# Reordering of the first attention head's start-up: input splits, projections of three token groups, RMS sums and bias-table work

A Trainium2 kernel in Tile, reviewed for correctness before it was run.

## The reference

~~~python
import math
import jax, jax.numpy as jnp
from jax import lax
import numpy as np
D_MODEL = 1024
BATCH = 1
SEQ = 1024
DEPTH = 1
N_META = 16
D_MIX = D_MODEL
EPS = 1e-6
DIFF_HEADS = 4
DIFF_QK_DIM = 64
DIFF_V_DIM = 2 * DIFF_QK_DIM
DIFF_WIDTH = DIFF_HEADS * DIFF_V_DIM
ATTN_BLOCK = 128
REL_BUCKETS = 32
REL_MAX_DIST = 128
HGRN_HEADS = 4
HGRN_EXPAND = 128
HGRN_WIDTH = D_MIX - DIFF_WIDTH
HGRN_HEAD_V = HGRN_WIDTH // HGRN_HEADS
HGRN_KDIM = HGRN_HEADS * HGRN_EXPAND
HGRN_CHUNK = 16
COL_SIZES = [DIFF_HEADS * 2 * DIFF_QK_DIM,
             DIFF_HEADS * 2 * DIFF_QK_DIM,
             DIFF_WIDTH,
             HGRN_KDIM,
             HGRN_KDIM,
             HGRN_WIDTH,
             HGRN_WIDTH]
IN_COLS = sum(COL_SIZES)
SPLITS = [int(s) for s in np.cumsum(COL_SIZES)[:-1]]
D_FF = 2816
CONV_WIDTH = 3
kernel_name = "hymba_diffattn_hgrn2_convffn_layer"
def rmsnorm(x, g):
    xf = x.astype(jnp.float32)
    y = xf * lax.rsqrt(jnp.mean(xf * xf, axis=-1, keepdims=True) + EPS)
    return (y * g.astype(jnp.float32)).astype(x.dtype)
def rel_bucket(dist):
    n = jnp.maximum(dist, 0)
    max_exact = REL_BUCKETS // 2
    nf = jnp.maximum(n, 1).astype(jnp.float32)
    large = max_exact + (jnp.log(nf / max_exact) / math.log(REL_MAX_DIST / max_exact)
                         * (REL_BUCKETS - max_exact)).astype(jnp.int32)
    large = jnp.minimum(large, REL_BUCKETS - 1)
    return jnp.where(n < max_exact, n, large)
def diff_attention(q, k, v, lam_vecs, subln, rel_table, lam_init):
    B, L, _ = q.shape
    nblk = -(-L // ATTN_BLOCK)
    Lp = nblk * ATTN_BLOCK
    pad = Lp - L
    f32 = jnp.float32
    lv = lam_vecs.astype(f32)
    lam = jnp.exp(jnp.sum(lv[0] * lv[1])) - jnp.exp(jnp.sum(lv[2] * lv[3])) + lam_init
    qh = q.reshape(B, L, DIFF_HEADS, 2, DIFF_QK_DIM).transpose(0, 2, 3, 1, 4)
    kh = k.reshape(B, L, DIFF_HEADS, 2, DIFF_QK_DIM).transpose(0, 2, 3, 1, 4)
    vh = v.reshape(B, L, DIFF_HEADS, DIFF_V_DIM).transpose(0, 2, 1, 3)
    qh = jnp.pad(qh, ((0, 0), (0, 0), (0, 0), (0, pad), (0, 0)))
    kh = jnp.pad(kh, ((0, 0), (0, 0), (0, 0), (0, pad), (0, 0)))
    vh = jnp.pad(vh, ((0, 0), (0, 0), (0, pad), (0, 0))).astype(f32)
    qb = jnp.moveaxis(qh.reshape(B, DIFF_HEADS, 2, nblk, ATTN_BLOCK, DIFF_QK_DIM), 3, 0)
    k_pos = jnp.arange(Lp)
    scale = DIFF_QK_DIM ** -0.5
    def block(args):
        i, qblk = args
        q_pos = i * ATTN_BLOCK + jnp.arange(ATTN_BLOCK)
        dist = q_pos[:, None] - k_pos[None, :]
        bias = jnp.moveaxis(rel_table.astype(f32)[rel_bucket(dist)], -1, 0)
        s = jnp.einsum('bhmqd,bhmkd->bhmqk', qblk, kh).astype(f32) * scale + bias[None, :, None]
        s = jnp.where(dist >= 0, s, -jnp.inf)
        p = jax.nn.softmax(s, axis=-1)
        attn = p[:, :, 0] - lam * p[:, :, 1]
        return jnp.einsum('bhqk,bhkd->bhqd', attn, vh)
    o = lax.map(block, (jnp.arange(nblk), qb))
    o = jnp.moveaxis(o, 0, 2).reshape(B, DIFF_HEADS, Lp, DIFF_V_DIM)[:, :, :L]
    o = rmsnorm(o, subln) * (1.0 - lam_init)
    return o.transpose(0, 2, 1, 3).reshape(B, L, DIFF_WIDTH).astype(v.dtype)
def hgrn2(q, f_logit, i_in, g, lb, gnorm):
    B, L, _ = q.shape
    nC = L // HGRN_CHUNK
    f32 = jnp.float32
    f = lb + (1.0 - lb) * jax.nn.sigmoid(f_logit.astype(f32))
    log_f = jnp.log(f)
    kk = 1.0 - f
    def to_chunks(t, d):
        t = t.astype(f32).reshape(B, nC, HGRN_CHUNK, HGRN_HEADS, d)
        return jnp.transpose(t, (1, 0, 3, 2, 4))
    qc = to_chunks(q, HGRN_EXPAND) * (HGRN_EXPAND ** -0.5)
    kc = to_chunks(kk, HGRN_EXPAND)
    gc = to_chunks(log_f, HGRN_EXPAND)
    vc = to_chunks(i_in, HGRN_HEAD_V)
    causal = jnp.tril(jnp.ones((HGRN_CHUNK, HGRN_CHUNK), dtype=bool))
    def step(S, inp):
        qh, kh, vh, gh = inp
        G = jnp.cumsum(gh, axis=2)
        o_inter = jnp.einsum('bhtk,bhkv->bhtv', qh * jnp.exp(G), S)
        diff = G[:, :, :, None, :] - G[:, :, None, :, :]
        decay = jnp.exp(jnp.where(causal[:, :, None], diff, -jnp.inf))
        A = jnp.einsum('bhtk,bhsk,bhtsk->bhts', qh, kh, decay)
        o = o_inter + jnp.einsum('bhts,bhsv->bhtv', A, vh)
        G_last = G[:, :, -1]
        S_new = jnp.exp(G_last)[..., None] * S + jnp.einsum(
            'bhsk,bhsv->bhkv', kh * jnp.exp(G_last[:, :, None] - G), vh)
        return S_new, o
    S0 = jnp.zeros((B, HGRN_HEADS, HGRN_EXPAND, HGRN_HEAD_V), f32)
    _, o = lax.scan(step, S0, (qc, kc, vc, gc))
    o = jnp.transpose(o, (1, 0, 3, 2, 4)).reshape(B, L, HGRN_HEADS, HGRN_HEAD_V)
    gate = jax.nn.silu(g.astype(f32).reshape(B, L, HGRN_HEADS, HGRN_HEAD_V))
    o = rmsnorm(o, gnorm) * gate
    return o.reshape(B, L, HGRN_WIDTH).astype(q.dtype)
def conv_ffn(a, w_up, conv_w, conv_b, w_down):
    u = a @ w_up
    C = u.shape[-1]
    u = lax.conv_general_dilated(
        u, conv_w[:, None, :].astype(u.dtype), window_strides=(1,),
        padding=[(CONV_WIDTH - 1, 0)], dimension_numbers=('NWC', 'WIO', 'NWC'),
        feature_group_count=C) + conv_b
    gate, up = jnp.split(u, 2, axis=-1)
    return (jax.nn.gelu(gate, approximate=True) * up) @ w_down
def setup_inputs(seed: int = 0) -> dict:
    key = jax.random.key(seed)
    ks = jax.random.split(key, 17)
    f32 = jnp.float32
    def nrm(k, shape, s):
        return jax.random.normal(k, shape, f32) * s
    def gain(k, shape):
        return 1.0 + 0.02 * jax.random.normal(k, shape, f32)
    return {
        "x": nrm(ks[0], (BATCH, SEQ, D_MODEL), 1.0),
        "meta_tokens": nrm(ks[1], (N_META, D_MODEL), 1.0),
        "rel_bias_table": nrm(ks[2], (REL_BUCKETS, DIFF_HEADS), 0.5),
        "hgrn_lb_logits": nrm(ks[3], (DEPTH + 1, HGRN_KDIM), 0.1),
        "ln_mix_pre": gain(ks[4], (DEPTH, D_MODEL)),
        "ln_mix_post": gain(ks[5], (DEPTH, D_MODEL)),
        "w_in": nrm(ks[6], (DEPTH, D_MODEL, IN_COLS), D_MODEL ** -0.5),
        "diff_lambda": nrm(ks[7], (DEPTH, 4, DIFF_QK_DIM), 0.1),
        "diff_subln": gain(ks[8], (DEPTH, DIFF_V_DIM)),
        "hgrn_gnorm": gain(ks[9], (DEPTH, HGRN_HEAD_V)),
        "w_out": nrm(ks[10], (DEPTH, D_MIX, D_MODEL), D_MIX ** -0.5),
        "ln_ffn_pre": gain(ks[11], (DEPTH, D_MODEL)),
        "ln_ffn_post": gain(ks[12], (DEPTH, D_MODEL)),
        "w_ffn_up": nrm(ks[13], (DEPTH, D_MODEL, 2 * D_FF), D_MODEL ** -0.5),
        "ffn_conv_w": nrm(ks[14], (DEPTH, CONV_WIDTH, 2 * D_FF), CONV_WIDTH ** -0.5),
        "ffn_conv_b": nrm(ks[15], (DEPTH, 2 * D_FF), 0.01),
        "w_ffn_down": nrm(ks[16], (DEPTH, D_FF, D_MODEL), D_FF ** -0.5),
    }
def reference(x, meta_tokens, rel_bias_table, hgrn_lb_logits, ln_mix_pre, ln_mix_post,
              w_in, diff_lambda, diff_subln, hgrn_gnorm, w_out, ln_ffn_pre, ln_ffn_post,
              w_ffn_up, ffn_conv_w, ffn_conv_b, w_ffn_down):
    B = x.shape[0]
    meta = jnp.broadcast_to(meta_tokens[None].astype(x.dtype), (B, N_META, D_MODEL))
    h = jnp.concatenate([meta, x], axis=1)
    lb_all = jnp.cumsum(jax.nn.softmax(hgrn_lb_logits.astype(jnp.float32), axis=0), axis=0)
    for l in range(DEPTH):
        a = rmsnorm(h, ln_mix_pre[l])
        proj = a @ w_in[l]
        dq, dk, dv, hq, hf, hi, hg = jnp.split(proj, SPLITS, axis=-1)
        lam_init = 0.8 - 0.6 * math.exp(-0.3 * l)
        y_diff = diff_attention(dq, dk, dv, diff_lambda[l], diff_subln[l], rel_bias_table, lam_init)
        y_hgrn = hgrn2(hq, hf, hi, hg, lb_all[l], hgrn_gnorm[l])
        mix = jnp.concatenate([y_diff, y_hgrn], axis=-1) @ w_out[l]
        h = h + rmsnorm(mix, ln_mix_post[l])
        a = rmsnorm(h, ln_ffn_pre[l])
        y = conv_ffn(a, w_ffn_up[l], ffn_conv_w[l], ffn_conv_b[l], w_ffn_down[l])
        h = h + rmsnorm(y, ln_ffn_post[l])
    return h[:, N_META:, :]
_drawn_inputs = setup_inputs
def setup_inputs(seed=0):
    import zlib
    import numpy as np
    out = dict(_drawn_inputs(seed))
    spreads = {}
    factors = {'ln_mix_post': 3.299,
     'diff_subln': 4.154,
     'hgrn_gnorm': 5.17,
     'ln_ffn_pre': 3.39,
     'ln_ffn_post': 4.999,
     'ffn_conv_b': 6.939}
    for name, (base, spread) in spreads.items():
        noise = np.random.default_rng([zlib.crc32(name.encode()), seed]).standard_normal(out[name].shape)
        drawn = base * np.exp(spread * noise) if base else spread * noise
        out[name] = __import__('jax').numpy.asarray(drawn.astype(out[name].dtype))
    for name, factor in factors.items():
        out[name] = (out[name] * factor).astype(out[name].dtype)
    return out
~~~

## The kernel before

This version passed the check below.

Parts that the change does not touch are left out, as marked.

~~~python
import math
from contextlib import ExitStack, nullcontext
import concourse.bass as bass
import concourse.tile as tile
from concourse import mybir
from concourse._compat import with_exitstack
from concourse.masks import make_identity
F32 = mybir.dt.float32
F32R = mybir.dt.float32r
U8 = mybir.dt.uint8
AF = mybir.ActivationFunctionType
ALU = mybir.AluOpType
AX = mybir.AxisListType
PSUM = bass.MemoryType.PSUM
P = 128
META = 16
SEQ = 1024
L = META + SEQ
D = 1024
KD = D // P
DFF = 2816
NF = DFF // P
HEADS = 4
NBLK = 9
EPS = 1e-6
BIG = 9.0e18
NEG = -3.0e38
GROUPS = [(0, 3), (3, 6), (6, 9)]
WN = [258, 256]
C0 = [0, 514]
FA, FH, FO = 840, 800, 740
WR = 4
# ... lines 33 to 38 left out
class Ordered:
    def __init__(self, tc, engine, state):
        self.tc, self.engine, self.state = tc, engine, state
    def __getattr__(self, name):
# ... lines 43 to 46 left out
        return issue
def interleave(dense, sides, fill, lead=0):
    sides = list(sides)
    live = True
    def feed(budget):
        nonlocal live
        while live and budget > 0:
            c = next(dense, False)
            if c is False:
                live = False
# ... lines 57 to 61 left out
    while sides:
        for s in list(sides):
            c = next(s, False)
            if c is False:
                sides.remove(s)
# ... lines 67 to 70 left out
def layer_kernel(ctx: ExitStack, tc: tile.TileContext, x, meta, xt, table, lbl, gpre, gpost, win,
# ... lines 72 to 74 left out
    V, A = Ordered(tc, nc.vector, state), Ordered(tc, nc.scalar, state)
    G = Ordered(tc, nc.gpsimd, state)
    T, SY = nc.tensor, nc.sync
    def pool(name, bufs, side="left", space=None):
        kw = {"side": side} if space is None else {"space": space}
        cm = tc.tile_pool(name=name, bufs=bufs, reuse_waits="tile", **kw)
# ... lines 81 to 91 left out
    def const(shape, name, dt=F32):
        return cp.tile(shape, dt, tag=name, name=name)
# ... lines 94 to 110 left out
    hsc = dp.tile([SEQ, D], F32, tag="hsc", name="hsc")
    gsc = dp.tile([DFF, SEQ], F32, tag="gsc", name="gsc")
    tsc = dp.tile([4, DFF // 2, 512], F32, tag="tsc", name="tsc")
    msc = dp.tile([NBLK, P, 2, KD * P], F32, tag="msc", name="msc")
    rsc = dp.tile([HEADS, P * 384], F32, tag="rsc", name="rsc")
    def ps_in(name):
        return pp.tile([P, 512], F32, tag="ip", name=name, bufs=deep["ip"])
    def ps_m(name):
        return pp.tile([P, 512], F32, tag="m", name=name, bufs=deep["m"])
    def ps_s(name):
        return pp.tile([P, 2, 512], F32, tag="S", name=name)
# ... lines 122 to 128 left out
    def load_split(src, name, where=None, bufs=4):
        raw = wp.tile([P, 512], F32, tag="wr", name=f"wr_{name}", bufs=WR)
        hi = (where or wp).tile([P, 512], F32R, tag="wh", name=f"wh_{name}", bufs=bufs)
        lo = (where or wp).tile([P, 512], F32R, tag="wl", name=f"wl_{name}", bufs=bufs)
# ... lines 133 to 139 left out
    MIX = {"X0": 2064, "X1": 2176, "X2": 2080}
    def mix_tile(tag, dt, name):
        return mxp.tile([P, MIX[tag]], dt, tag=tag, name=name)
    def gap(where, name, n):
        where.tile([P, n // 4], F32, tag=name, name=name, bufs=1)
    def long_tile(name):
        return mix_tile("X0", F32, name)
    def parts_tile(name):
        return mxp.tile([P, 2, 384], F32R, tag="ms", name=f"ms{name}", bufs=2)
# ... lines 149 to 155 left out
    ahi, alo = (atp.tile([P, KD, P * NBLK], F32R, tag=t, name=t) for t in ("ahi", "alo"))
# ... lines 157 to 182 left out
    def load_m(m, name, where=None, bufs=4):
        return [load_split(win[m][:, 512 * c: 512 * (c + 1)], f"{name}_{c}", where, bufs) for c in range(2)]
    def proj_group(g, parts, name, evac):
        b0, b1 = GROUPS[g]
        t0, t1 = start(b0), start(b1 - 1) + P
        n = t1 - t0
        pt = ps_in(f"pi_{name}_{g}")
        for k in range(KD):
            yield from proj_step(pt[:, :n], parts, k, t0, t1, lambda: evac(g, b0, b1, t0, t1, pt[:, :n]))
    def proj_step(pt, parts, k, t0, t1, evac):
        cost = max(115.0, 0.42 * (t1 - t0))
        hi, lo = parts[k // 4]
        s = slice(P * (k % 4), P * (k % 4 + 1))
        ts = slice(place(t0), place(t0) + t1 - t0)
# ... lines 197 to 201 left out
        if k == KD - 1:
            evac()
        yield cost
    gcol = zp.tile([P, KD], F32, tag="gcol", name="gcol", bufs=1)
    ones = zp.tile([P, P], F32, tag="ones", name="ones", bufs=1)
# ... lines 207 to 209 left out
    for g, (b0, b1) in enumerate(GROUPS):
        w = KD * (start(b1 - 1) + P - start(b0))
        raw = mix_tile("X1", F32, "xr0") if g == 0 else zp.tile([P, w], F32, tag=f"xr{g}", name=f"xr{g}", bufs=1)
# ... lines 213 to 219 left out
    def xs_(g):
        t0, t1 = span(g)
        return slice(place(t0), place(t0) + t1 - t0)
    def x_hi(g, k):
        return A.mul(ahi[:, k, xs_(g)], xr[g][:, k], gcol[:, k:k + 1])
    def x_lo(g, k):
        return V.scalar_tensor_tensor(alo[:, k, xs_(g)], xr[g][:, k], gcol[:, k:k + 1], ahi[:, k, xs_(g)].bitcast(F32), ALU.mult, ALU.subtract)
    def x_squares(g, k0, k1):
        A.activation(xr[g][:, k0:k1], xr[g][:, k0:k1], AF.Square)
    def x_sum(g):
        t0, t1 = span(g)
        sq = zp.tile([P, 384], F32, tag="sq", name=f"sq{g}", bufs=2)[:, :t1 - t0]
        V.tensor_reduce(sq, xr[g].rearrange("p k t -> p t k"), axis=AX.X, op=ALU.add)
        return sq
    def x_rstd(g, sq):
        t0, t1 = span(g)
        pt = ps_m(f"prs{g}")[:, :t1 - t0]
        T.matmul(pt, ones, sq, start=True, stop=True)
        return rstd_of(rs[:, t0:t1], pt, D)
    def smalls():
        lg = zp.tile([P, 2, HEADS], F32, tag="lg", name="lg", bufs=1)
# ... lines 241 to 246 left out
        lmx = zp.tile([P, HEADS], F32, tag="lmx", name="lmx", bufs=1)
# ... lines 248 to 256 left out
    def lam_terms():
        lv = zp.tile([P, 4, 64], F32, tag="lv", name="lv", bufs=1)
        SY.dma_start(lv, lamv.to_broadcast([P, 256]))
        le = zp.tile([P, 2], F32, tag="le", name="le", bufs=1)
# ... lines 261 to 266 left out
    def bias_tables():
        oh = zp.tile([64, 384], F32R, tag="oh", name="oh", bufs=1)
        raw = zp.tile([P, 384], F32, tag="rb", name="ohr", bufs=1)[:64]
        tb = zp.tile([64, HEADS], F32, tag="tb", name="tb", bufs=1)
# ... lines 271 to 273 left out
        tbb = zp.tile([64, HEADS, P], F32R, tag="tbb", name="tbb", bufs=1)
# ... lines 275 to 278 left out
        for h in range(HEADS):
            pt = ps_m(f"pb{h}")
            T.matmul(pt[:, :384], tbb[:, h], oh, start=True, stop=True)
            rb = zp.tile([P, 384], F32, tag="rb", name=f"rb{h}", bufs=1)
# ... lines 283 to 312 left out
    def hgrn_in(h):
        t = {
            "f": hp.tile([P, L], F32, tag="f", name=f"f{h}"),
            "kr": hp.tile([P, L], F32, tag="kr", name=f"kr{h}"),
            "vn": hp.tile([P, NBLK, P], F32, tag="vn", name=f"vn{h}"),
# ... lines 318 to 329 left out
        def ev_i(g, b0, b1, t0, t1, pt):
            ht = hp.tile([P, 384], F32, tag="ht", name=f"ht{h}_{g}", bufs=3)
            V.tensor_tensor(ht[:, : t1 - t0], pt, rs[:, t0:t1], op=ALU.mult)
            late.append((t["vn"], ht, b0, b1, f"vh{h}_{g}"))
        def ev_g(g, b0, b1, t0, t1, pt):
            if g == 0:
                t["gate"] = hp.tile([P, L], F32, tag="gate", name=f"gate{h}")
            s = hp.tile([P, 384], F32, tag="sg", name=f"sg{h}_{g}")[:, : t1 - t0]
# ... lines 338 to 341 left out
        return t, [(16 + h, f"hf{h}", ev_f), (12 + h, f"hq{h}", ev_q), (20 + h, f"hi{h}", ev_i), (24 + h, f"hg{h}", ev_g)]
    def flush():
        while late:
            to_nat(*late.pop(0))
    def hgrn_head(t, done=None):
        h, f, kr, vn = t["h"], t["f"], t["kr"], t["vn"]
        big = range(1, NBLK)
        t1 = hp.tile([P, L // 2], F32, tag="tt", name=f"tt{h}")
        t2 = hp.tile([P, 384], F32, tag="ht", name=f"t2{h}", bufs=3)[:, : L // 4]
        tree = [f, t1, t2]
        a32 = hp.tile([P, 384], F32, tag="sg", name=f"a32{h}")[:, :256].rearrange("p (n c) -> p n c", n=8)
# ... lines 353 to 428 left out
        def chain(g):
# ... lines 430 to 432 left out
            kn = hp.tile([P, 3, P], F32, tag="ht", name=f"kn{nm}", bufs=3)
# ... lines 434 to 442 left out
            for c in range(nn):
                b = b0 + c
                ns = hp.tile([P, P], F32, tag="st", name=f"st{nm}_{c}", bufs=5)
# ... lines 446 to 451 left out
            po = ps_s(f"po{nm}")[:, 0]
            for c, b in enumerate(blks):
                vs = slice(c * P, (c + 1) * P)
                T.matmul(po[:, vs], am[:, b - 1 if b else 8], vn[:, b], start=True, stop=(b == 0))
# ... lines 456 to 461 left out
            tail = normed(4 + h, b0, po[:, : 3 * P].rearrange("p (n c) -> p n c", n=3), on, ss, P, 3, gn, nm, q(t0, t9), t["gate"][:, t0:t9])
            next(tail)
            yield
            if b1 == NBLK and done is None:
# ... lines 466 to 470 left out
        chains = [chain(g) for g in range(3)]
        for step in range(6):
            for g in range(3):
                if 0 <= step - g:
                    next(chains[g], None)
            yield 2.5
        for c in chains:
            for _ in c:
                yield 1
    def norm_tiles(nm):
        return (hp.tile([P, 3, P], F32, tag="on", name=f"on{nm}", bufs=2),
                hp.tile([P, 8], F32, tag="nss", name=f"nss{nm}", bufs=2))
    def normed(k, b0, src, on, ss, C, n, gain, nm, raw=None, gate=None):
# ... lines 484 to 492 left out
        W = start(b0 + n - 1) + rows(b0 + n - 1) - start(b0)
# ... lines 494 to 504 left out
        if b0 == 0:
            hl = [m0_7[:, l, 0] if k == KD - 1 else m0[:, 32 * l + 2 * k:32 * l + 2 * k + 2] for l in range(2)]
            halves(hl[0], hl[1], slice(META - 2, META))
        first = max(b0, 1)
        if b0 + n > first:
            w = P * (b0 + n - first)
            m = parts_tile(nm)
            halves(m[:, 0, :w], m[:, 1, :w], slice(W - w, W))
            parts_store(k, first, b0 + n, m, 0)
        yield 1
    kl = [ap_.tile([P, L], F32R, tag=f"kl{m}", name=f"kl{m}") for m in range(2)]
    for m in range(2):
        G.memset(kl[m][64 * (1 - m): 64 * (2 - m)].bitcast(F32), 0.0)
    az = [ap_.tile([P, P], F32, tag=f"az{m}", name=f"az{m}") for m in range(2)]
    def attn_in(h):
        qs = [ap_.tile([P, L], F32R, tag=f"q{m}", name=f"q{m}_{h}") for m in range(2)]
        ks = [ap_.tile([P, L], F32R, tag=f"k{m}", name=f"k{m}_{h}") for m in range(2)]
        vn = ap_.tile([P, NBLK, P], F32, tag="avn", name=f"avn{h}")
        G.memset(vn[:, 0], 0.0)
        rr = ap_.tile([P, 256], F32, tag="rr", name=f"rr{h}")
        own = [slice(0, 64), slice(64, 128)]
        oth = [slice(64, 128), slice(0, 64)]
        def scaled(nm, g, t0, t1, pt):
            vt = ap_.tile([P, 384], F32, tag="vt", name=f"{nm}{h}_{g}", bufs=3)[:, : t1 - t0]
# ... lines 529 to 550 left out
    def attn(h, tens):
# ... lines 552 to 554 left out
        def scores(i):
            r = rows(i)
            q0 = start(i)
            W = q0 + r
            nm = f"{h}_{i}"
            pb = ap_.tile([P, 2, L], F32, tag="pb", name=f"pb{nm}", bufs=2)
            st = ap_.tile([P, 12], F32, tag="st", name=f"ast{nm}", bufs=3)
# ... lines 562 to 568 left out
            if W <= 512:
                S = ps_s(f"S{nm}")
# ... lines 571 to 577 left out
            else:
                for m in range(2):
                    S = ps_s(f"S{nm}_{m}")
# ... lines 581 to 589 left out
                    else:
                        E = ps_s(f"E{nm}_{m}")[:, 0]
# ... lines 592 to 607 left out
        def values(i):
            r = rows(i)
            q0 = start(i)
            W = q0 + r
            nm = f"{h}_{i}"
            pb = pend.pop(i)
            pieces = [list(range(j, min(j + 4, i + 1))) for j in range(0, i + 1, 4)]
            ats = []
            for pi, blks in enumerate(pieces):
                pt = ps_m(f"pt{nm}_{pi}")
                at = ap_.tile([P, len(blks) if pi == 2 else 4, P], F32, tag=f"at{pi // 2}", name=f"at{nm}_{pi}", bufs=2 - pi // 2)
                for jj, j in enumerate(blks):
                    b = rows(j) if i == 0 else P
                    T.transpose(pt[:b, jj * r:(jj + 1) * r], pb[:r, 0, start(j):start(j) + b], ident[:r, :r])
                pv = pt.rearrange("p (j q) -> p j q", j=4)[:, :, :r] if r == P else None
                n0 = len(blks)
                if pi == 0:
                    A.copy(az[i % 2][:META, :r], pt[:META, :r])
                lo = 1 if pi == 0 else 0
                if n0 > lo:
                    (A.copy if pi % 2 and i != NBLK - 2 else V.tensor_copy)(at[:, lo:n0], pv[:, lo:n0])
                ats.append(at)
                yield 0.8 if i < 4 else 0.6
            pend["ats"] = ats, pieces
        def apply(i):
            r = rows(i)
            q0 = start(i)
            W = q0 + r
            nm = f"{h}_{i}"
            ats, pieces = pend.pop("ats")
            if "tail" in pend and i != 1:
                yield from pend.pop("tail")
            po = ps_m(f"pa{nm}")
            for pi, blks in enumerate(pieces):
                for jj, j in enumerate(blks):
                    w_ = ats[pi][:, jj] if j else az[i % 2]
                    T.matmul(po[:, :P], w_, vn[:, j], start=(j == 0), stop=(j == i))
            if i == 0 or i % 3 == (1 if i < 3 else 0):
                pend["on"] = norm_tiles(f"a{nm}") + (i,)
            on, ss, i0 = pend["on"]
            A.activation(on[:r, i - i0], po[:r, :P], AF.Square, accum_out=ss[:r, i - i0:i - i0 + 1])
            A.copy(on[:r, i - i0], po[:r, :P])
            s0 = pend.pop(("sum", i))
            V.scalar_tensor_tensor(ss[:r, 4 + i - i0:5 + i - i0], s0, EPS, s0, ALU.mult, ALU.mult)
            yield 1
            if i == 0 or i % 3 == 2:
                n = i - i0 + 1
                tail = normed(h, i0, on[:r, :n], on, ss, r, n, sub8, f"a{nm}")
                next(tail)
                pend["tail"] = tail
        yield from scores(0)
        yield from scores(1)
        yield 1.5
        yield from values(0)
        for i in range(NBLK):
            if i + 2 < NBLK:
                ahead = scores(i + 2)
                yield next(ahead)
            yield from apply(i)
            if i + 2 < NBLK:
                yield from ahead
            if i + 2 == NBLK:
                yield 2
            if i + 1 < NBLK:
                yield from values(i + 1)
        carry.append(pend.pop("tail"))
    def dense(tiles, preload=None, side=iter(())):
        parts = preload
        for idx, (m, name, evac) in enumerate(tiles):
            if parts is None:
                parts = load_m(m, name)
            nxt = load_m(tiles[idx + 1][0], tiles[idx + 1][1]) if idx + 1 < len(tiles) else None
            next(side, None)
            for g in range(3):
                for step, c in enumerate(proj_group(g, parts, name, evac)):
                    if step == (8 if idx or g else 14):
                        flush()
                    yield c
            parts = nxt
    t_a, tiles = attn_in(0)
    SY.dma_start(gcol, gpre)
    raw2 = mix_tile("X0", F32, "raw2")
    raws, parts = {}, [[None, None] for _ in range(3)]
    def load_raw(j, c):
        raws[j, c] = raw2[:, 512 * c:512 * c + 512] if j == 2 else wp.tile([P, 512], F32, tag="wr", name=f"wr_{tiles[j][1]}_{c}", bufs=WR)
        SY.dma_start(raws[j, c], win[tiles[j][0]][:, 512 * c: 512 * (c + 1)])
    for c in range(2):
        load_xt(0, 4 * c, 4 * c + 4)
        for j in range(2):
            load_raw(j, c)
    for c in range(2):
        load_raw(2, c)
    for g in (1, 2):
        for c in range(2):
            load_xt(g, 4 * c, 4 * c + 4)
    third = [ap_.tile([P, 4, 512], F32R, tag="pb", name=f"w3{c}", bufs=2) for c in range(2)]
    for c in range(2):
        for j in range(3):
            if j < 2:
                parts[j][c] = tuple(wp.tile([P, 512], F32R, tag=t, name=f"{t}_{tiles[j][1]}_{c}", bufs=4) for t in ("wh", "wl"))
            else:
                parts[j][c] = third[c][:, 0], third[c][:, 1]
    def w_hi(j, c, eng):
        (eng.copy if eng is A else eng.tensor_copy)(parts[j][c][0], raws[j, c])
    def w_lo(j, c, eng):
        eng.tensor_tensor(parts[j][c][1], raws[j, c], parts[j][c][0].bitcast(F32), op=ALU.subtract)
    class Kinds:
        def __init__(self, j, g, bank):
            self.j, self.g = j, g
            self.t0, self.t1 = span(g)
            self.cs = xs_(g)
            self.pt = bank(f"pi_{tiles[j][1]}_{g}")[:, : self.t1 - self.t0]
            self.n = 0
        def mm(self, k, w, a):
            T.matmul(self.pt, parts[self.j][k // 4][w][:, P * (k % 4): P * (k % 4 + 1)], a[:, k, self.cs],
                     start=(self.n == 0), stop=(self.n == 3 * KD - 1))
            self.n += 1
        def part(self, half, w, a):
            for k in range(4 * half, 4 * half + 4):
                self.mm(k, w, a)
        def out(self):
            tiles[self.j][2](self.g, *GROUPS[self.g], self.t0, self.t1, self.pt)
    state["ordered"] = True
    for k in range(4):
        x_hi(0, k)
    w_hi(0, 0, G)
    w_hi(1, 0, V)
    for k in range(4):
        x_lo(0, k)
    w_lo(0, 0, G)
    for k in range(4, KD):
        x_hi(0, k)
    w_hi(0, 1, G)
    w_hi(1, 1, V)
    for k in range(4, KD):
        x_lo(0, k)
    w_lo(0, 1, G)
    w_lo(1, 0, G)
    w_lo(1, 1, G)
    w_hi(2, 0, A)
    x_squares(0, 0, 4)
    w_hi(2, 1, A)
    x_squares(0, 4, KD)
    w_lo(2, 0, V)
    sq = x_sum(0)
    w_lo(2, 1, G)
    dq, dk, dv = first = [Kinds(j, 0, ps_in) for j in range(3)]
    for half in range(2):
        for a in (ahi, alo):
            for kd in (dq, dk):
                kd.part(half, 0, a)
    for a in (ahi, alo):
        for half in range(2):
            dv.part(half, 0, a)
    for kd in (dq, dk):
        for half in range(2):
            kd.part(half, 1, ahi)
    x_rstd(0, sq)
    for half in range(2):
        dv.part(half, 1, ahi)
    for kd in first:
        kd.out()
    for m in range(2):
        G.memset(az[m], 0.0)
    for k in range(KD):
        x_hi(1, k)
        x_lo(1, k)
    for c in range(2):
        x_squares(1, 4 * c, 4 * c + 4)
    sq = x_sum(1)
    second = [Kinds(j, 1, ps_m) for j in range(3)]
    for k in range(KD):
        for kd in second:
            kd.mm(k, 0, ahi)
            kd.mm(k, 1, ahi)
        if k == 1:
            flush()
    smalls()
    lam_terms()
    tables = bias_tables()
    for j, kd in enumerate(second):
        if j == 2:
            x_rstd(1, sq)
        for half in range(2):
            kd.part(half, 0, alo)
    for kd in second:
        kd.out()
    for k in range(KD):
        x_hi(2, k)
        last_lo = x_lo(2, k)
    for c in range(2):
        x_squares(2, 4 * c, 4 * c + 4)
    sq = x_sum(2)
    state["ordered"] = False
    def head0():
        for j, (m, name, evac) in enumerate(tiles):
            for step, c in enumerate(proj_group(2, parts[j], name, evac)):
                if (j, step) == (0, 8):
                    flush()
                if (j, step) == (0, 20):
                    x_rstd(2, sq)
                yield c
    interleave(head0(), [tables], 2600)
    close(z_cm, p_cm)
    p_cm, pp = pool("ps", 2, space=PSUM)
    deep.update(ip=2, m=2)
    h_cm, hp = pool("hgrn", 1, "right")
    mask = hp.tile([P, 5, 16], U8, tag="mask", name="mask")
    SY.dma_start(mask, masks)
    ident32 = hp.tile([P, 32], F32, tag="ident32", name="ident32")
    V.tensor_reduce(ident32, ident.rearrange("p (g j) -> p j g", g=4), axis=AX.X, op=ALU.add)
    am = hp.tile([P, NBLK, P], F32, tag="am", name="am")
    G.memset(am, 0.0)
    for h in range(HEADS):
        t_h, tiles_h = hgrn_in(h)
        interleave(dense(tiles_h, None, wd_sums), [attn(h, t_a)] + carried(), FA, 1500)
        if h < HEADS - 1:
            t_a, tiles_a = attn_in(h + 1)
            interleave(dense(tiles_a, None, wd_sums), [hgrn_head(t_h)] + carried(), FH, 1500)
    close(at_cm)
    ws_cm, wsp = pool("wosplit", 6)
    gap(wsp, "gap0", 384)
    wo_cm, wop = pool("wo", 7)
    ml_cm, mlp = pool("mixload", 1)
    y_cm, yp = pool("y0", 1)
    y0 = yp.tile([P, NBLK, 512], F32, tag="y0", name="y0")
    ssy = yp.tile([P, NBLK, 4], F32, tag="ssy", name="ssy")
    gpo0 = yp.tile([P, 512], F32, tag="gpo0", name="gpo0")
    wo_low = {}
    def load_wo(n):
        res = []
        for k in range(KD):
            raw = wp.tile([P, 512], F32, tag="wr", name=f"wor{n}_{k}", bufs=WR)
            last_load.append(SY.dma_start(raw, wout[P * k: P * (k + 1), 512 * n: 512 * (n + 1)]))
            if n == 0 and k < 2:
                hi = wp.tile([P, 512], F32R, tag="wh", name=f"woh{n}_{k}", bufs=4)
                lo = wp.tile([P, 512], F32R, tag="wl", name=f"wol{n}_{k}", bufs=4)
            elif k < 5 if n == 0 else k > 5:
                hi, lo = (wsp.tile([P, 512], F32R, tag="wd", name=f"wo{x}{n}_{k}") for x in "hl")
            else:
                hi = wop.tile([P, 512], F32R, tag="woh", name=f"woh{n}_{k}")
                lo = wop.tile([P, 512], F32R, tag="wol", name=f"wol{n}_{k}")
            if n == 0:
                split(hi, lo, raw, V if 0 < k < 4 else G)
            else:
                with tc.issue_after(ends["a"].ins), tc.issue_after(ends["v"].ins):
                    wo_low[k] = split(hi, lo, raw, V if k % 2 else G, halved[0])
            res.append((hi, lo))
        return res
    def tok(i):
        return (2, 14) if i == 0 else (P, start(i))
    def out_part(m, py, wo, ks, first, last):
        r = m.shape[-1]
        for k in ks:
            hi, lo = wo[k]
            mh, ml = m[:, 0, k], m[:, 1, k]
            T.matmul(py[:r], mh, hi, start=(first and k == ks[0]), stop=False)
            yield 216
            T.matmul(py[:r], mh, lo, start=False, stop=False)
            yield 216
            T.matmul(py[:r], ml, hi, start=False, stop=(last and k == ks[-1]))
            yield 216
    def meta_part(py, wo, full):
        for k in range(KD - 1):
            hi, lo = wo[k]
            both = [(34, hi), (2, lo)]
            if k == KD - 2:
                both.reverse()
            for i, (r, w) in enumerate(both):
                T.matmul(py[:r], m0[:, 2 * k:2 * k + r], w, start=(k == 0 and i == 0), stop=(r == 34 and k == KD - 2))
                yield 216
            if k == 0 and full:
                yield from out_part(m0_7, py, wo[KD - 1:], range(1), False, False)
    SLOTS = (("X1", "X2", "mp", "X1", "X2", "mp", "X1", "X2"), ("mp", "X1", "X2", "mp", "X1", "X2", "mp", "X1"))
    def block_tile(n, i):
        tag = SLOTS[n][i - 1]
        if tag == "mp":
            return mlp.tile([P, 2, KD, P], F32R, tag="mp", name=f"mp{n}_{i}")
        return mix_tile(tag, F32R, f"mp{n}_{i}")[:, : 2 * KD * P].rearrange("p (l k t) -> p l k t", l=2, k=KD)
    def block_load(m, i, k0, k1):
        return SY.dma_start(m[:, :, k0:k1].bitcast(F32).rearrange("p l k t -> p l (k t)"), msc[i][:, :, P * k0:P * k1])
    def first_load(i):
        blocks[i] = block_tile(0, i)
        block_load(blocks[i], i, 0, 4)
        loaded[i] = block_load(blocks[i], i, 4, 7)
    def second_load(i):
        blocks[i] = block_tile(1, i)
        block_load(blocks[i], i, 0, 4)
        block_load(blocks[i], i, 4, 7 if i == 1 else 8)
    blocks, loaded = {}, {}
    first_load(1)
    first_load(2)
    wo0 = load_wo(0)
    SY.dma_start(gpo0, gpost[:, :512].to_broadcast([P, 512]))
    def y0_gain(p):
        r = tok(p)[0]
        return G.tensor_tensor(y0[:r, p], y0[:r, p], gpo0[:r], op=ALU.mult)
    def out_last(p):
        r = tok(p)[0]
        py = ps_b(f"pz{p}")
        m = m0_7 if p == 0 else k7(p)
        for _ in out_part(m, py, wo0[KD - 1:], range(1), True, True):
            pass
        V.tensor_tensor(y0[:r, p], y0[:r, p], py[:r], op=ALU.add)
        junk = qp.tile([P, 512], F32, tag="junk", name=f"jz{p}", bufs=1)
        A.activation(junk[:r], y0[:r, p], AF.Square, accum_out=ssy[:r, p, 0:1])
        A.activation(ssy[:r, p, 0:1], ssy[:r, p, 0:1], AF.Identity, bias=eps[:r], scale=1.0 / D)
        if p < 3:
            y0_gain(p)
    def out_first():
        pys = {}
        steps = [(1, 0), (2, 0), (1, 1), (2, 1), (1, 2), (2, 2)] + [(i, c) for i in range(3, NBLK) for c in range(3)]
        KS = (range(0, 2), range(2, 4), range(4, 7))
        for i, c in steps:
            if c == 0:
                pys[i] = ps_s(f"py0_{i}")[:, 0] if i < 3 else ps_in(f"py0_{i}")
                if 2 < i + 1 < NBLK:
                    first_load(i + 1)
                elif i == NBLK - 1:
                    second_load(1)
            yield from out_part(blocks[i], pys[i], wo0, KS[c], c == 0, c == 2)
            if c == 2:
                A.copy(y0[:, i], pys.pop(i))
            if i == 4 and c == 2:
                py = ps_in("py0_0")
                yield from meta_part(py, wo0, False)
                part = ap_.tile([P, L], F32, tag="q0", name="part")[:2, :512]
                A.copy(y0[:2, 0], py[:2])
                A.copy(part, py[32:34])
                G.tensor_tensor(y0[:2, 0], y0[:2, 0], part, op=ALU.add)
    interleave(out_first(), [hgrn_head(t_h, set())] + carried(), FO, 4200)
    close(h_cm, at_p_cm, p_cm)
    p_cm, pp = pool("ps3", 8, space=PSUM)
    def ps_b(name):
        return pp.tile([P, 512], F32, tag="b", name=name)
    sw_cm, swp = pool("sums", 1, "right")
    e_cm, ep = pool("early", 1, "right")
    b_cm, bp = pool("p2b", 1, "right")
    a_cms, at2 = [], []
    for p in (1, 0):
        a_cm, a2p = pool(f"a2_{p}", 1, "right")
        a_cms.append(a_cm)
        at2.append(a2p.tile([P, KD, 2 * WN[p]], F32, tag=f"at2_{p}", name=f"at2_{p}"))
    at2.reverse()
    q_cm, qp = pool("p2", 2, "right")
    raws, sums, made, marks = {}, {}, {}, {}
    def load_raw4(ft):
        raws.clear()
        for nm, m, c in (("11", ft, 0), ("22", ft + NF, 1), ("21", ft + NF, 0), ("12", ft, 1)):
            raws[nm] = swp.tile([P, 512], F32, tag="ra", name=f"ra{ft}_{nm}", bufs=5)
            with tc.issue_after(loaded[4].ins):
                SY.dma_start(raws[nm], wup[m][:, 512 * c: 512 * (c + 1)])
    def w_sum(nm, a, b, op):
        sums[nm] = wp.tile([P, 512], F32, tag="wr", name=f"ws{nm}", bufs=WR)
        G.tensor_tensor(sums[nm], a, b, op=op)
        return sums[nm]
    def prep(q):
        ft, j = divmod(q, 7)
# ... lines 966 to 971 left out
        elif j == 1:
            src = w_sum("2", sums["1"], raws["11"], ALU.subtract)
        elif j == 2:
            src = sums["1"]
        elif j == 3:
            src = w_sum("3", raws["11"], raws["21"], ALU.subtract)
# ... lines 978 to 981 left out
        else:
            src = w_sum("4", raws["12"], sums["2"], ALU.subtract)
        where = swp if q % 2 else wp
        hi = where.tile([P, 512], F32R, tag="wh", name=f"uh{q}", bufs=4)
        lo = where.tile([P, 512], F32R, tag="wl", name=f"ul{q}", bufs=4)
# ... lines 987 to 989 left out
    def prep_plain():
        load_raw4(0)
        for j, nm in enumerate(("11", "12", "21", "22")):
            where = swp if j % 2 else wp
            hi = where.tile([P, 512], F32R, tag="wh", name=f"uh{nm}", bufs=4)
            lo = where.tile([P, 512], F32R, tag="wl", name=f"ul{nm}", bufs=4)
# ... lines 996 to 999 left out
    xh0 = ep.tile([P, 2 * D], F32, tag="e0", name="xh0")
    gap(ep, "gap5", 192)
    m7 = ep.tile([P, 8 * WN[0]], F32R, tag="e1", name="m7")[:, 16:].rearrange("p (b l t) -> p b l t", b=8, l=2)
# ... lines 1003 to 1007 left out
    gfb = qp.tile([P, D], F32, tag="gfb", name="gfb", bufs=1)
# ... lines 1009 to 1011 left out
    def load_xh(i):
        r = tok(i)[0]
        if i:
            xhs[i] = qp.tile([P, D], F32, tag="xh", name=f"xh{i}")
# ... lines 1016 to 1018 left out
    def post(i, py, free=None):
# ... lines 1020 to 1025 left out
        else:
            a2 = bp.tile([P, D], F32, tag="a2", name=f"a2_{i}", bufs=1)
        tmp = qp.tile([P, 512], F32, tag="tmp", name=f"tmp{i}", bufs=1)
        junk = qp.tile([P, 512], F32, tag="junk", name=f"junk{i}", bufs=1)
# ... lines 1030 to 1065 left out
    def t_tiles(p, j, where, tag):
        tag, n, off = (tag + (8 * WN[p], 0)[len(tag) - 1:])[:3]
        both = where.tile([P, n], F32R, tag=tag, name=f"t{p}_{j}")[:, off:off + 8 * WN[p]].rearrange("p (a c) -> p a c", a=8)
# ... lines 1069 to 1152 left out
    def outputs(ft, p):
        if ft == 1 or ft and ft % 2 == NF % 2:
            if p == 0:
                return [dn.tile([P, 2 * WN[0]], F32, tag="gk", name=f"{t}{ft}_{p}") for t in ("ug", "uu")]
            return [dn.tile([P, 512], F32R, tag=g, name=f"{t}{ft}_{p}").bitcast(F32) for g, t in (("gh", "ug"), ("gl", "uu"))]
        return [xup.tile([P, 2 * WN[0]], F32, tag=t, name=f"{t}{ft}_{p}") for t in ("ug", "uu")]
    def conv(ft, p, side, u):
        m = ft + NF * side
        w = 2 * WN[p] - 2
        c = cv.tile([P, 514], F32, tag=f"c{side}", name=f"c{side}_{ft}_{p}", bufs=2 if side else 3)[:, :w]
# ... lines 1163 to 1189 left out
    def unit(ft, p, bank):
# ... lines 1191 to 1195 left out
        pair = mxp.tile([P, 768], F32, tag="ms", name=f"xu_{nm}", bufs=2)
        x1, u2 = pair[:, :n], pair[:, WN[0]:WN[0] + n]
        u3 = xup.tile([P, WN[0]], F32, tag="u3", name=f"u3_{nm}")[:, :n]
        def mm(j, pt, first):
            hi, lo = made[7 * ft + j]
            th, tl = tt[p][j]
            for k in range(4):
                s = slice(P * k, P * (k + 1))
                T.matmul(pt, hi[:, s], th[:, k], start=(first and k == 0), stop=False, skip_group_check=True)
                T.matmul(pt, hi[:, s], tl[:, k], start=False, stop=False, skip_group_check=True)
                T.matmul(pt, lo[:, s], th[:, k], start=False, stop=(k == 3), skip_group_check=True)
# ... lines 1207 to 1235 left out
    p0 = plain_unit(0, ps_b)
    next(p0)
    trans(7)
    t_split(1, 0, quarter(1, 0), tp, "t1_0")
    t_split(1, 4, quarter(1, 4), tp, "t1_4")
    for _ in range(3):
        next(p0)
    trans(8)
    t_split(1, 7, quarter(1, 7), tp, "t1_5")
# ... lines 1245 to 1251 left out
    for j in range(4):
        with tc.issue_after(wo_low[5].ins), tc.issue_after(wo_low[4].ins):
            prep(7 + j)
        next(p1)
    t_sums(1, t2p, (tp, "t1_5"))
    close(a_cms.pop(), b_cm)
# ... lines 1258 to 1266 left out
    NH = NF // 2
    LOOK = 3
    ORDER = (1, 2, 5, 6, 3, 7, 4)
# ... lines 1270 to 1272 left out
    def g_in(k, half, nm):
        t = dn.tile([P, 2 * WN[0]], F32, tag="gk", name=f"gi{nm}_{k}")[:, :512]
        SY.dma_start(t, g_src(k, half))
        return t
    def w_in(pr, k):
        t = swp.tile([P, 512], F32, tag="ra", name=f"wi{pr}_{k}", bufs=5)
# ... lines 1279 to 1284 left out
    def operands(pr, k, loaded=None):
# ... lines 1286 to 1306 left out
        gh = dn.tile([P, 512], F32R, tag="gh", name=f"gh{nm}")
        gl = dn.tile([P, 512], F32R, tag="gl", name=f"gl{nm}")
        split(gh, gl, a, V)
        wh = wp.tile([P, 512], F32R, tag="wh", name=f"wh{nm}", bufs=4)
        wl = wp.tile([P, 512], F32R, tag="wl", name=f"wl{nm}", bufs=4)
        split(wh, wl, b, V)
        return gh, gl, wh, wl
    for ft in range(1, NF):
        units = [unit(ft, p, ps_b) for p in range(2)]
        for j in range(7):
# ... lines 1317 to 1319 left out
            for u in units:
                next(u)
            if j in (1, 3):
                with tc.issue_after(marks["last"].ins):
# ... lines 1324 to 1334 left out
    TAIL = 4
    keep.update({nm: fp.tile([P, NH, 512], F32, tag=nm, name=nm) for nm in ("ga", "gb", "gc", "gs")})
    c11 = fp.tile([P, 4, 512], F32, tag="c11", name="c11")
    x5 = fp.tile([P, 4, 512], F32, tag="x5", name="x5")
    gfo = fp.tile([P, D], F32, tag="gfo", name="gfo")
    ssd = fp.tile([P, 8, 2], F32, tag="ssd", name="ssd")
    x1 = ep.tile([P, 4, 512], F32, tag="e0", name="x1")
    u2 = ep.tile([P, 4, 512], F32, tag="e1", name="u2")
# ... lines 1343 to 1367 left out
    def squares(src, m, c):
        sq = wp.tile([P, 512], F32, tag="wr", name=f"sq{m}_{c}", bufs=WR)
        A.activation(sq, src, AF.Square, accum_out=ssd[:, m, c:c + 1])
    def rstd(m, c):
        s_ = ssd[:, m, c:c + 1]
# ... lines 1373 to 1378 left out
    def evac(pr, m, py):
# ... lines 1380 to 1390 left out
        elif pr == 3:
# ... lines 1392 to 1395 left out
            hh = fp.tile([P, D], F32, tag="hh", name=f"hh{m}", bufs=2)
# ... lines 1397 to 1419 left out
    def last_rows():
        parts = slice(0, 256), slice(256, 512)
        part = ssd[:, 0, 0:1]
        s_ = ssd[:, 7, 0:1]
        for q, cs in enumerate(parts):
# ... lines 1425 to 1428 left out
            sq = wp.tile([P, 512], F32, tag="wr", name=f"sq7_{2 + q}", bufs=WR)
            A.activation(sq[:, :256], c, AF.Square, accum_out=s_ if q else part)
            if q == 0:
                A.activation(part, part, AF.Identity, bias=ssd[:, 7, 1:2], scale=1.0 / D)
# ... lines 1433 to 1438 left out
        SY.dma_start(out[P * 7: P * 8, 512:], hh[:, 512:])
        for cs in parts:
            V.scalar_tensor_tensor(hh[:, cs], x1[:, 3, cs], s_, hh[:, cs], ALU.mult, ALU.add)
            SY.dma_start(out[P * 7: P * 8, cs], hh[:, cs])
    for i, (pr, k) in enumerate(steps):
        ahead(i + LOOK)
        if k == 0:
# ... lines 1446 to 1448 left out
            if pr == 4:
                hh4 = fp.tile([P, 4, D], F32, tag="gs", name="hh4")
# ... lines 1451 to 1455 left out
        for m in range(4):
            mms(i, m)
            if k == NH - 1:
                evac(pr, m, banks[pr][m])
    for m in range(3):
        for i in range(len(steps) - TAIL, len(steps)):
            mms(i, m)
        evac(4, m, banks[4][m])
    last_rows()
    close(f_cm, dn_cm, v_cm, e_cm, sw_cm, p_cm, d_cm, w_cm, c_cm)
_NAMES = ["x", "meta", "xt", "table", "lbl", "gpre", "gpost", "win", "lamv", "subln", "gnorm", "wout",
# ... lines 1467 to 1508 left out
def kernel(**inputs):
# ... lines 1510 to 1515 left out
    for name in _NAMES:
        a = arrays[name]
        feed[f"in_{name}_dram"] = a
        args.append(nc.dram_tensor(f"in_{name}_dram", a.shape, mybir.dt.from_np(a.dtype), kind="ExternalInput").ap())
    args.append(nc.dram_tensor("out_0_dram", (SEQ, D), F32, kind="ExternalOutput").ap())
# ... lines 1521 to 1525 left out
~~~

## The change

The start-up phase is rearranged so that TensorE does not wait for the norm statistics. The high and low input splits of groups 1 and 2 are all issued before any projection is evacuated. Squares, sums and small setup work follow, and the third group's projection starts before the second group's scale is computed. `head0` is defined earlier, advanced eight steps by hand and then handed to `interleave`, with its transposes and its `x_rstd(2, ...)` moved to later steps.

~~~diff
--- before.py
+++ after.py
@@ -726,8 +726,16 @@
             for k in range(4 * half, 4 * half + 4):
                 self.mm(k, w, a)
         def out(self):
             tiles[self.j][2](self.g, *GROUPS[self.g], self.t0, self.t1, self.pt)
+    def head0():
+        for j, (m, name, evac) in enumerate(tiles):
+            for step, c in enumerate(proj_group(2, parts[j], name, evac)):
+                if (j, step) == (0, 20):
+                    flush()
+                if (j, step) == (1, 16):
+                    x_rstd(2, sums[2])
+                yield c
     state["ordered"] = True
     for k in range(4):
         x_hi(0, k)
     w_hi(0, 0, G)
@@ -761,54 +769,51 @@
             dv.part(half, 0, a)
     for kd in (dq, dk):
         for half in range(2):
             kd.part(half, 1, ahi)
+    for k in range(2):
+        x_hi(1, k)
     x_rstd(0, sq)
     for half in range(2):
         dv.part(half, 1, ahi)
-    for kd in first:
-        kd.out()
-    for m in range(2):
-        G.memset(az[m], 0.0)
     for k in range(KD):
-        x_hi(1, k)
+        if k > 1:
+            x_hi(1, k)
         x_lo(1, k)
-    for c in range(2):
-        x_squares(1, 4 * c, 4 * c + 4)
-    sq = x_sum(1)
+    for k in range(KD):
+        x_hi(2, k)
+        x_lo(2, k)
     second = [Kinds(j, 1, ps_m) for j in range(3)]
     for k in range(KD):
         for kd in second:
             kd.mm(k, 0, ahi)
             kd.mm(k, 1, ahi)
-        if k == 1:
-            flush()
+    for kd in first:
+        kd.out()
+    for m in range(2):
+        G.memset(az[m], 0.0)
+    for g in (1, 2):
+        for c in range(2):
+            x_squares(g, 4 * c, 4 * c + 4)
+    sums = {1: x_sum(1)}
     smalls()
     lam_terms()
     tables = bias_tables()
     for j, kd in enumerate(second):
-        if j == 2:
-            x_rstd(1, sq)
         for half in range(2):
             kd.part(half, 0, alo)
+        if j == 1:
+            flush()
+            next(tables)
+    third_group = head0()
+    for _ in range(8):
+        next(third_group)
+    x_rstd(1, sums[1])
     for kd in second:
         kd.out()
-    for k in range(KD):
-        x_hi(2, k)
-        last_lo = x_lo(2, k)
-    for c in range(2):
-        x_squares(2, 4 * c, 4 * c + 4)
-    sq = x_sum(2)
+    sums[2] = x_sum(2)
     state["ordered"] = False
-    def head0():
-        for j, (m, name, evac) in enumerate(tiles):
-            for step, c in enumerate(proj_group(2, parts[j], name, evac)):
-                if (j, step) == (0, 8):
-                    flush()
-                if (j, step) == (0, 20):
-                    x_rstd(2, sq)
-                yield c
-    interleave(head0(), [tables], 2600)
+    interleave(third_group, [tables], 2600)
     close(z_cm, p_cm)
     p_cm, pp = pool("ps", 2, space=PSUM)
     deep.update(ip=2, m=2)
     h_cm, hp = pool("hgrn", 1, "right")
~~~

## The check

The check is the build for the chip, then a run in the instruction-level simulator with its race detector on. The run must end, and the outputs must be finite and agree with the reference within bounds. The ways it can end:

A. it passes
B. a data race: two accesses to the same memory (SBUF, PSUM or DRAM) that nothing orders, a PSUM bank conflict among them
C. a semaphore race: a wait that different increments can meet, or an increment or clear that is not ordered with a wait and can change what the wait sees
D. deadlock or hang: instructions wait on each other for ever, whether the build finds the cycle, the simulator stops, or the run times out
E. NaN or inf turns up in an output or on the way
F. wrong values: finite, but they differ from the reference by more than the check allows
G. a read of memory that was never written or still holds another tile's data, or an access out of bounds
H. the build refuses the kernel: no space, an operand or instruction that the hardware rules do not allow, or a check of the builder such as low-precision accumulation
I. the chip stops the program with an error

## The review, before the run

**`rs`, the per-token scale (highest risk).** `x_rstd(g, sq)` writes `rs[:, t0:t1]` for one group. The evacuations read that range, as `ev_i` does with `V.tensor_tensor(ht[...], pt, rs[:, t0:t1], op=ALU.mult)`. The attention helper `scaled(nm, g, t0, t1, pt)` has the same shape, and its name argument suggests use for q, k and v. Its body is not shown.
- Group 0: `x_rstd(0, sq)` is traced before `kd.out()` of `first`. Safe.
- Group 1: `x_rstd(1, sums[1])` is traced before `kd.out()` of `second`. Safe.
- Group 2: evacuation happens inside `proj_step`, at `if k == KD - 1: evac()`, before the last yield. Three products per k and KD = 8 give 24 steps, 0 to 23. The old trigger at `(0, 20)` confirms that a projection has more than 20.

So dq of group 2 is evacuated when step 23 of j = 0 is produced. Before the change, `x_rstd(2, sq)` sat at `(0, 20)`, three steps ahead of that. Now it sits at `(1, 16)`, which is 17 steps after it. dk (evacuated at 1,23) and dv (2,23) still come after the write, but dq does not.

Tile derives dependencies in trace order. The dq evacuation therefore has no writer to wait for, and the later write of `rs` waits for that read instead. Scheduling cannot repair this.

The group spans are 0–272, 272–656 and 656–1040, so the first two writes do not cover columns 656–1040. Those bytes are unwritten when dq reads them, and the simulator's fill there is NaN. The only escape is a q evacuation that does not use `rs`. Against it, every old ordering places the scale ahead of dq's `out`, and a per-query scale lies along the free axis of this layout.

**`sums` closure.** `sums[2] = x_sum(2)` runs before `interleave` reaches `(1, 16)`. The eight early `next(third_group)` calls cover steps 0–7 and touch neither trigger. The later rebinding of `sums` happens after `head0` ends. Safe.

**`xr`, `ahi`, `alo`.** `x_squares(g)` overwrites `xr[g]` in place. It now follows both `x_hi` and `x_lo` of groups 1 and 2, so the splits see unsquared data. Safe.

**`sq`, two slots.** `sq2` reuses the slot of `sq0`, whose reader is the `x_rstd(0)` matmul, traced much earlier. Safe.

**PSUM `m` slots.** First writes run prs0, three for `second`, the group-0 transpose, possibly a bias-table tile, then prs1. `second` holds three until its `out`. The others have consumers traced before `x_rstd(1)` on the ordered engines, so one spare slot is enough. The bank count is in hidden lines, but the old order also needed at least four.

**PSUM `ip` slots.** `first` holds three. They are evacuated before `third_group` takes its first, and those evacuations wait only on group 0's scale. No cycle.

**Ordered V/A/G chains.** x_hi and x_lo of group 2 now precede `first`'s evacuation. They wait only on input DMAs and `gcol`. `second`'s matmuls need `ahi` and separate banks. No cycle found.

**`late` and `vt`.** dv of group 0 is flushed after j == 1, and dv of group 1 at `(0, 20)`. Group 2 is flushed in the next `dense`, as before. Three `vt` slots suffice.

**`tables`.** One step now runs in ordered mode, and the rest resumes in `interleave`. The generator is not restarted.

**Removed `last_lo`.** No shown line uses it; a hidden use would break the build.

**Numerics.** Products and splits are unchanged.

Least trusted place: `if (j, step) == (1, 16): x_rstd(2, sums[2])`, against dq's evacuation at (0, 23).

Chances: A 20%, B 2%, C 1%, D 6%, E 21%, F 3%, G 43%, H 3%, I 1%.
Forecast: G.

## The result

The version read memory that it had not written, or went out of bounds.

~~~text
RuntimeError: Attempt to read data for sbuf tensor rs_112 (id: 23) accessed memory that's uninitialized
~~~

## The repair

A later version passed the same check. Against the failing version:

~~~diff
--- before.py
+++ after.py
@@ -721,25 +721,30 @@
         def mm(self, k, w, a):
             T.matmul(self.pt, parts[self.j][k // 4][w][:, P * (k % 4): P * (k % 4 + 1)], a[:, k, self.cs],
                      start=(self.n == 0), stop=(self.n == 3 * KD - 1))
             self.n += 1
         def part(self, half, w, a):
             for k in range(4 * half, 4 * half + 4):
                 self.mm(k, w, a)
         def out(self):
             tiles[self.j][2](self.g, *GROUPS[self.g], self.t0, self.t1, self.pt)
+    outs = []
     def head0():
         for j, (m, name, evac) in enumerate(tiles):
-            for step, c in enumerate(proj_group(2, parts[j], name, evac)):
-                if (j, step) == (0, 20):
-                    flush()
-                if (j, step) == (1, 16):
+            for step, c in enumerate(proj_group(2, parts[j], name, lambda *a: outs.append((evac, a)))):
+                if step == 20 and j < 2:
+                    to_nat(*late.pop(0))
+                if (j, step) == (1, 12):
                     x_rstd(2, sums[2])
+                if (j, step) >= (1, 12):
+                    while outs:
+                        ev, a = outs.pop(0)
+                        ev(*a)
                 yield c
     state["ordered"] = True
     for k in range(4):
         x_hi(0, k)
     w_hi(0, 0, G)
     w_hi(1, 0, V)
     for k in range(4):
         x_lo(0, k)
     w_lo(0, 0, G)
@@ -781,42 +786,41 @@
         x_lo(1, k)
     for k in range(KD):
         x_hi(2, k)
         x_lo(2, k)
     second = [Kinds(j, 1, ps_m) for j in range(3)]
     for k in range(KD):
         for kd in second:
             kd.mm(k, 0, ahi)
             kd.mm(k, 1, ahi)
-    for kd in first:
-        kd.out()
-    for m in range(2):
-        G.memset(az[m], 0.0)
+    sums = {}
     for g in (1, 2):
         for c in range(2):
             x_squares(g, 4 * c, 4 * c + 4)
-    sums = {1: x_sum(1)}
-    smalls()
-    lam_terms()
-    tables = bias_tables()
-    for j, kd in enumerate(second):
+        if g == 1:
+            sums[1] = x_sum(1)
+            for kd in first:
+                kd.out()
+    for m in range(2):
+        G.memset(az[m], 0.0)
+    for kd in second:
         for half in range(2):
             kd.part(half, 0, alo)
-        if j == 1:
-            flush()
-            next(tables)
     third_group = head0()
-    for _ in range(8):
+    for _ in range(12):
         next(third_group)
     x_rstd(1, sums[1])
     for kd in second:
         kd.out()
     sums[2] = x_sum(2)
+    smalls()
+    lam_terms()
+    tables = bias_tables()
     state["ordered"] = False
     interleave(third_group, [tables], 2600)
     close(z_cm, p_cm)
     p_cm, pp = pool("ps", 2, space=PSUM)
     deep.update(ip=2, m=2)
     h_cm, hp = pool("hgrn", 1, "right")
     mask = hp.tile([P, 5, 16], U8, tag="mask", name="mask")
     SY.dma_start(mask, masks)
     ident32 = hp.tile([P, 32], F32, tag="ident32", name="ident32")
~~~

## Which parts matter

Each of these was run through the same check:

- only the part of the repair at lines 730 to 737 (from `def head0():`) of the failing version: was refused by the build ("IndexError: pop from empty list /   line 820, in layer_kernel: interleave(third_group, [tables], 2600) /   line 68, in interleave: feed(fill * (c or 1))")
- only the part of the repair at lines 790 to 793 (from `for kd in first:`) of the failing version: read memory that it had not written, or went out of bounds, as before
- only the part of the repair at lines 814 to 814 (from `state["ordered"] = False`) of the failing version: read memory that it had not written, or went out of bounds, as before
- the repair without its part at lines 730 to 737 (from `def head0():`) of the failing version: read memory that it had not written, or went out of bounds, as before
- the repair without its part at lines 797 to 808 (from `sums = {1: x_sum(1)}`) of the failing version: was refused by the build ("IndexError: pop from empty list /   line 820, in layer_kernel: interleave(third_group, [tables], 2600) /   line 68, in interleave: feed(fill * (c or 1))")

## Why

**The fault.** `head0` scales the third token group's first projection before the scale for that group exists.

`x_rstd(g, sq)` writes only its own group's columns: `return rstd_of(rs[:, t0:t1], pt, D)`. With `GROUPS = [(0, 3), (3, 6), (6, 9)]` and 16 meta rows in front, the groups cover columns 0–272, 272–656 and 656–1040. After `x_rstd(0, sq)` and `x_rstd(1, sums[1])`, columns 656–1040 of `rs` are still unwritten.

Within `head0`, `proj_step` evacuates by itself at the last k: `if k == KD - 1:` then `evac()`, before it yields. At three products per k, step 23 is the last step of each of the three projections.
- dq is evacuated at (0, 23).
- dk is evacuated at (1, 23).
- dv is evacuated at (2, 23).

The failing version has `if (j, step) == (1, 16):` before `x_rstd(2, sums[2])`. That is 17 steps after dq's evacuation. The version that passed had the call at `(0, 20)`, three steps ahead of it.

Dependencies follow the order in which the code issues instructions. The dq read therefore has no writer to wait for, and the later write waits for that read. The simulator reports `sbuf tensor rs_112`, `uninitialized`. dq is the only group-2 evacuation ahead of the write.

**What cures it.** The repair passes `lambda *a: outs.append((evac, a))` as the evacuation, so at (0, 23) dq is only queued. At (1, 12) `x_rstd(2, sums[2])` is issued, and directly after it `while outs:` calls the queued evacuation. From then on each evacuation runs in the same step that queues it. The order of write and read is now right, so this is a cure and not a silenced check.

**What the runs of parts decide.**
- The whole repair without the `head0` part still reads unwritten memory. The `head0` part is necessary.
- The `head0` part alone does not build: `pop from empty list`. It replaces one `flush()` by two `to_nat(*late.pop(0))`, at step 20 of j = 0 and of j = 1. The failing version's `flush()` after j == 1 of the `second` loop has already drained group 0's entry, so only group 1's is left. This assumes that one entry is queued per dv evacuation, which the error fits.
- The repair without lines 797 to 808 ends in the same error by another route. Lines 790 to 793 have lost `for kd in first: kd.out()`, and the lines that issue it again are in the missing part. Group 0's entry is then never queued.
- Lines 790 to 793 alone, and line 814 alone, leave the read of unwritten memory.

So lines 797 to 808 are needed because they issue `first`'s evacuations again and keep the count of entries in `late` right, not because of the order of the `rs` write and read. Moving `smalls()`, `lam_terms()` and `bias_tables()`, and going from 8 to 12 early steps, play no part in the order of write and read.

Putting `x_rstd(2, sums[2])` back at `(0, 20)` should also remove the read, since `sums[2] = x_sum(2)` is issued before `interleave`. This is not run.

**Not settled.** The message names the tensor but neither the reading instruction nor the columns. The body of the dq evacuation is among the lines left out, so its use of `rs` is inferred. No run separates the deferral in `head0` from the move of `x_rstd` to (1, 12). The run with lines 790 to 793 alone also drops `first`'s evacuations, so its failure need not be the same read.

## On a chip

It would do harm: nothing would hold the dq evacuation back until the scale was written, so it would scale the queries of the last 384 tokens by whatever bytes lay in `rs`, and the attention outputs for them would be wrong or not finite unless those bytes happened to hold the right scale. This rests on the issue order in the code and on the inferred use of `rs` in the evacuation; no chip run is shown.

## The review in hindsight

The review was right in both cause and letter. The deciding step was to look for the evacuation inside `proj_step` rather than among the visible `out()` calls, and to place it at (0, 23) against the trigger: "Now it sits at `(1, 16)`, which is 17 steps after it." It then worked out the spans and saw that columns 656–1040 have no earlier writer.

It also handled the hidden evacuation body soundly: it named "a q evacuation that does not use `rs`" as the only escape, and noted that every old ordering put the scale ahead of dq's `out`. The run without the `head0` part of the repair bears this out.

It put 21% on E, having noted that the simulator's fill is NaN. The tool stopped at the read itself, as the forecast letter had it.

## What to carry to other kernels

When a producer is moved to a later step of a generator, write down the step at which each consumer is issued, including consumers called from inside a helper at its last iteration. Dependencies follow issue order, so a read issued before its only write does not wait for it. A tensor filled by column range needs this check for each range: here the ranges of groups 0 and 1 were written in time and the third was not. When a drain of a queue is replaced by single pops, count the entries again, since two of the partial repairs failed on an empty list.
